# A change to a kernel

A Trainium2 kernel in raw Bass. Each change is traced through the code before it is run; then its result is given, and at the end why.

## The inputs

From the reference program:

~~~python
D_MODEL = 1024
BATCH = 1
SEQ = 256
DEPTH = 2
GRID_W = 64
NA_HEADS = 8
NA_HEAD_DIM = 64
NA_WIDTH = NA_HEADS * NA_HEAD_DIM
NA_KR_MAX = 8
NA_KW = 16
HY_WIDTH = 512
HY_SHORT = 3
HY_POS_BANDS = 16
HY_POS_DIM = 1 + 2 * HY_POS_BANDS
HY_FFN_HIDDEN = 64
HY_DECAY_TARGET = 1e-2
HY_FAST_PCT = 0.3
HY_SLOW_PCT = 1.5
HY_FILTER_SCALE = 0.03
N_BRANCHES = 2
IN_WIDTH = 3 * NA_WIDTH + 3 * HY_WIDTH + N_BRANCHES * D_MODEL
PEER_HEADS = 8
PEER_NKEYS = 128
PEER_N = PEER_NKEYS * PEER_NKEYS
PEER_DKEY = 256
PEER_TOPK = 16
PEER_CHUNK = 128
EPS = 1e-6
kernel_name = "hybrid_na_hyena_peer_encoder"
_drawn_inputs = setup_inputs
def setup_inputs(seed: int = 0) -> dict:
    key = jax.random.key(seed)
    ks = iter(jax.random.split(key, 32))
    def nrm(shape, scale):
        return jax.random.normal(next(ks), shape, jnp.float32) * scale
    return {
        "x": nrm((BATCH, SEQ, D_MODEL), 1.0),
        "norm1_g": 1.0 + nrm((DEPTH, D_MODEL), 0.02),
        "w_in": nrm((DEPTH, D_MODEL, IN_WIDTH), D_MODEL ** -0.5),
        "gate_b": nrm((DEPTH, N_BRANCHES, D_MODEL), 0.02),
        "na_q_g": 1.0 + nrm((DEPTH, NA_HEAD_DIM), 0.02),
        "na_k_g": 1.0 + nrm((DEPTH, NA_HEAD_DIM), 0.02),
        "na_rpb": nrm((DEPTH, NA_HEADS, 2 * NA_KR_MAX - 1, 2 * NA_KW - 1), 0.02),
        "hy_conv_w": nrm((DEPTH, HY_SHORT, 3 * HY_WIDTH), HY_SHORT ** -0.5),
        "hy_conv_b": nrm((DEPTH, 3 * HY_WIDTH), 0.02),
        "hy_w1": nrm((DEPTH, HY_POS_DIM, HY_FFN_HIDDEN), HY_POS_DIM ** -0.5),
        "hy_b1": nrm((DEPTH, HY_FFN_HIDDEN), 0.02),
        "hy_freq": 1.0 + nrm((DEPTH, HY_FFN_HIDDEN), 0.02),
        "hy_w2": nrm((DEPTH, HY_FFN_HIDDEN, HY_FFN_HIDDEN), HY_FFN_HIDDEN ** -0.5),
        "hy_b2": nrm((DEPTH, HY_FFN_HIDDEN), 0.02),
        "hy_w3": nrm((DEPTH, HY_FFN_HIDDEN, 2 * HY_WIDTH), HY_FILTER_SCALE * HY_FFN_HIDDEN ** -0.5),
        "hy_bias": nrm((DEPTH, HY_WIDTH), 1.0),
        "w_up_na": nrm((DEPTH, NA_WIDTH, D_MODEL), NA_WIDTH ** -0.5),
        "w_up_hy": nrm((DEPTH, HY_WIDTH, D_MODEL), HY_WIDTH ** -0.5),
        "w_out": nrm((DEPTH, D_MODEL, D_MODEL), D_MODEL ** -0.5),
        "norm2_g": 1.0 + nrm((DEPTH, D_MODEL), 0.02),
        "peer_wq": nrm((DEPTH, D_MODEL, PEER_HEADS * PEER_DKEY), D_MODEL ** -0.5),
        "peer_subkeys": nrm((DEPTH, PEER_HEADS, 2, PEER_NKEYS, PEER_DKEY // 2), (PEER_DKEY // 2) ** -0.5),
        "peer_u": nrm((DEPTH, PEER_N, D_MODEL), D_MODEL ** -0.5),
        "peer_v": nrm((DEPTH, PEER_N, D_MODEL), D_MODEL ** -0.5),
    }
def setup_inputs(seed=0):
    import zlib
    import numpy as np
    out = dict(_drawn_inputs(seed))
    spreads = {}
    factors = {'gate_b': 8.0,
     'na_q_g': 8.0,
     'na_k_g': 8.0,
     'na_rpb': 8.0,
     'hy_b1': 8.0,
     'hy_freq': 8.0,
     'hy_b2': 8.0,
     'norm2_g': 8.0,
     'peer_wq': 2.918,
     'peer_subkeys': 2.918,
     'peer_u': 3.248,
     'peer_v': 2.905}
    for name, (base, spread) in spreads.items():
        noise = np.random.default_rng([zlib.crc32(name.encode()), seed]).standard_normal(out[name].shape)
        drawn = base * np.exp(spread * noise) if base else spread * noise
        out[name] = __import__('jax').numpy.asarray(drawn.astype(out[name].dtype))
    for name, factor in factors.items():
        out[name] = (out[name] * factor).astype(out[name].dtype)
    return out
~~~

## The kernel

This version passes the check below. Parts that the changes do not touch are left out, as marked.

~~~python
import math
from contextlib import ExitStack
import numpy as np
import concourse.bass as bass
from concourse import mybir
from concourse.alu_op_type import AluOpType as ALU
P = 128
D = 1024
S = 256
DEPTH = 2
GRID_W = 64
ROWS = S // GRID_W
# ... lines 13 to 21 left out
NK = 128
TOPK = 16
EPS = 1e-6
KT = D // P
TT = S // P
# ... lines 27 to 30 left out
T_VT = T_U + NK
TILES = T_VT + NK
GROUPS = TILES // RING
# ... lines 34 to 41 left out
TOK = 4
# ... lines 43 to 63 left out
WEIGHT_SCALE = 2.0 ** 15
# ... lines 65 to 70 left out
        self.sem, self.per_layer = sem, per_layer
    def at(self, layer, count):
        return layer * self.per_layer + count
def encoder_kernel(nc, x_in, stream, subkeys, cols, ffn_cols, w1_in, w2_in, w3_in, skip_in, rpb_in,
                   pos_in, dft_in, decay_in, spread_in, mask_in, mats_in, iota_in, out):
    ctx = ExitStack()
    with ctx:
# ... lines 78 to 81 left out
        def sig(name, per_layer):
            return Signal(sem(name), per_layer)
# ... lines 84 to 86 left out
        xT = sb("xT", [P, KT, S])
# ... lines 88 to 99 left out
        cols_sb = sb("cols_sb", [P, DEPTH, N_COLS])
        half_gate_b = sb("half_gate_b", [P, DEPTH, 16])
# ... lines 102 to 110 left out
        bank = [ctx.enter_context(nc.psum_tensor(f"bank{i}", [P, 512], F32)) for i in range(8)]
# ... lines 112 to 174 left out
        s_rest = part(88, 2 * PH, NK)
        cand = part(96, PH, CANDS)
        cand_rest = part(104, PH, CANDS)
        pick = part(112, PH * TOPK, TOPK)
        top_s = part(120, 2 * PH, TOPK)
        top_i = part(121, 2 * PH, TOPK, dt=U32)
        top_if = part(122, PH, 2, TOPK)
        place_f = part(123, PH * TOPK)
        best_i = part(123.5, PH, TOPK, dt=U32)
        rank = part(124, 2, PH * TOPK, dt=U32)
        rank_f = part(125, 2, PH * TOPK)
        best_all = part(126, TT, PH * TOPK)
        expd = part(127, TT, PH * TOPK)
        slots = norm_tmp[:, :, :].rearrange("p a b -> p (a b)").rearrange("p (t c s) -> p t c s", t=TT, c=3)
        u_lo = norm_tmp[:, 0:2, :]
        q_lo = weighted_j[:, :, :, :, :, :].rearrange("p n a c k t -> p (n a c k t)").bitcast(F32)[
            :, 0:2 * S].rearrange("p (n t) -> p n t", n=2)
        keys_ps = bank[4][:, 0:NK]
        iota_ps = bank[4][:, NK:NK + TOPK]
        index_ps = bank[4][:, S:2 * S].rearrange("p (h s k) -> p h s k", s=2, k=TOPK)
        second_ps = bank[5][:, 0:PH * TOPK].rearrange("p (h k) -> p h k", k=TOPK)
        second_of_ps = bank[5][:, P:2 * P]
        weight_ps = bank[4][:, S:S + WEIGHT_PARTS * P]
        v_out = part(8, 4, 512)
        ms_ps, rms_ps = bank[4][:, 0:S], bank[4][:, S:2 * S]
        v_ms_ps, v_tmp_ps = bank[5][:, 0:TT], bank[5][:, TT:2 * TT]
        h_ps = [bank[6], bank[7]]
        mask_ps = bank[7][:, 0:S]
        attn_ps = [bank[7][:, 0:S]] * (NH // 2 - 1) + [bank[2][:, S:2 * S]]
        delta = [bank[2], bank[3], bank[4], bank[5]]
        fresh = [bank[6][:, n * S:(n + 1) * S] for n in range(2)]
        last_fresh = [bank[2 + n][:, 0:S] for n in range(2)]
        cols_in = sem("cols_in")
        eps_set = sem("eps_set")
        zeros_set = sem("zeros_set")
        head_loaded = [sem(f"head_loaded{tile}") for tile in range(AHEAD)]
        iota_in_sbuf = sem("iota_in_sbuf")
        mats_loaded = sem("mats_loaded")
        x_loaded = [sem(f"x_loaded{b}") for b in range(KT // 2)]
        net_in = sig("net_in", 16 * 4)
        taps_in = sig("taps_in", 16 * 4)
        tables_in = sig("tables_in", 16 * (1 + ROWS))
        table_in = sig("table_in", 16)
        dft_hi_ready = sig("dft_hi_ready", 1)
        dft_lo_ready = sig("dft_lo_ready", 1)
        filters_hi_ready = sig("filters_hi_ready", 4)
        filters_lo_ready = sig("filters_lo_ready", 4)
        z_hi_ready = sig("z_hi_ready", TT)
        z_lo_ready = sig("z_lo_ready", TT)
        subk_in = sig("subk_in", 16)
        ring_full = [sig(f"ring_full{s}", 16 * GROUPS) for s in range(RING)]
        hi_ready = sig("hi_ready", 2 * TILES)
        lo_ready = [sig(f"lo_ready{half}", TILES) for half in range(2)]
        tile_done = sig("tile_done", TILES)
        e_hi_ready = sig("e_hi_ready", NK)
        e_lo_ready = sig("e_lo_ready", NK)
        x_summed = sig("x_summed", KT // 2)
        x_kept = sig("x_kept", KT // 2)
        half_done = sig("half_done", 4)
        layer_chain = sem("layer_chain")
# ... lines 235 to 282 left out
        merged_sum = sig("merged_sum", KT)
        merged_hi_ready = sig("merged_hi_ready", KT)
        out_sum = sig("out_sum", KT)
        bias_ready = sig("bias_ready", 1)
        conv_done = sig("conv_done", 4)
        hyena_ready = sig("hyena_ready", 4)
        up_used = sig("up_used", 16)
        out_used = sig("out_used", 8)
        score_done = sig("score_done", 8)
        score_copied = sig("score_copied", 8)
        gelu_done = sig("gelu_done", NK)
        best_ready = sig("best_ready", 1)
        expd_ready = sig("expd_ready", 1)
        slots_ready = sig("slots_ready", 1)
        slotT_done = sig("slotT_done", TT)
        route_done = sig("route_done", 1)
        onehot_j_made = sig("onehot_j_made", TGROUPS)
        onehot_ready = sig("onehot_ready", TGROUPS)
        u_lo_ready = sig("u_lo_ready", LATE)
        u_sum = sig("u_sum", LATE)
        first_lo_ready = sig("first_lo_ready", ROUTED)
        first_sum = sig("first_sum", ROUTED)
        g_done = sig("g_done", TGROUPS)
        g_used = sig("g_used", TGROUPS)
        late_stored = sig("late_stored", LATE)
        v_sum = sig("v_sum", 1)
        early_sum = sig("early_sum", 1)
# ... lines 310 to 315 stand in the diff
        block = ctx.enter_context(nc.Block())
        @block.sync
        def _(sp):
            def load(n, slot):
                sp.dma_start(ring[:, slot, :], stream[bass.ds(n, 1), :, :].rearrange("a p n -> (a p) n")
                             ).then_inc(ring_full[slot].sem, 16)
            def refill(turn, slot):
                for half in range(2):
                    sp.wait_ge(lo_ready[half].sem, turn * RING + (slot + 1 - RING))
                load(turn * RING + slot, slot)
            def layer_loads(l):
                at = slice(l, l + 1)
                def small(signal, dst, src):
                    sp.dma_start(dst, src).then_inc(signal.sem, 16)
                def offsets(r):
                    qt, p0 = r // 2, (r % 2) * GRID_W
                    small(tables_in, bias[p0:p0 + GRID_W, qt, :, :].rearrange("c h s -> c (h s)"),
                          rpb_in[at, r, :, :, :, :].rearrange("a c h k n -> (a c) (h k n)"))
                if l:
                    sp.wait_ge(x_summed.sem, x_summed.at(l - 1, 1))
                small(net_in, w1[0:POS, :], w1_in[at].rearrange("a p n -> (a p) n"))
                small(net_in, pos[0:POS, :, :], pos_in)
                small(net_in, ffn_col[:, 0:3], ffn_cols[at].rearrange("a p n -> (a p) n"))
                small(net_in, w2, w2_in[at].rearrange("a p n -> (a p) n"))
                def taps(slot):
                    if slot == 0:
                        small(taps_in, spread, spread_in)
# ... lines 343 to 357 left out
                    for slot in (2 * (r % 2), 2 * (r % 2) + 1):
                        refill(l * GROUPS + 3 + r // 2, slot)
                        if slot % 2 == 0:
                            offsets(r)
                with sp.Fori(l * GROUPS + 5, (l + 1) * GROUPS) as turn:
                    for slot in range(RING):
                        refill(turn, slot)
            def load_x(b):
                two = slice(2 * b, 2 * b + 2)
                sp.dma_start(xT[:, two, :], x_in[:, two, :]).then_inc(x_loaded[b], 16)
            def load_half(tile, half):
                columns = slice(half * HT, (half + 1) * HT)
                sp.dma_start(ring[:, tile, columns], stream[tile:tile + 1, :, columns].rearrange("a p n -> (a p) n")
                             ).then_inc((head_loaded[tile], ring_full[tile].sem)[half], 16)
            load_half(0, 0)
            load_x(0)
            load_half(1, 0)
            load_x(1)
            load_x(2)
            load_half(0, 1)
            load_x(3)
            load_half(1, 1)
            sp.dma_start(iota[:, :], iota_in).then_inc(iota_in_sbuf, 16)
            sp.dma_start(mats[:, :, :], mats_in).then_inc(mats_loaded, 16)
            load(2, 2)
            load(3, 3)
            for l in range(DEPTH):
                layer_loads(l)
# ... lines 386 to 396 stand in the diff
                part_ = 2 * (tile % AHEAD) + half
                eng.tensor_tensor(w_lo[:, part_, :], ring[:, tile % RING, half * HT:(half + 1) * HT],
                                  w_hi[:, part_, :].bitcast(F32), ALU.subtract).then_inc(lo_ready[half].sem, 1)
        @block.gpsimd
        def _(pool):
            def low_half(l, tile, half, nr):
                pool.wait_ge(hi_ready.sem, hi_ready.at(l, nr))
                part_ = 2 * (tile % AHEAD) + half
                pool.tensor_tensor(w_lo[:, part_, :], ring[:, tile % RING, half * HT:(half + 1) * HT],
                                   w_hi[:, part_, :].bitcast(F32), ALU.subtract).then_inc(lo_ready[half].sem, 1)
            def pool_layer(l):
                if l:
                    pool.wait_ge(layer_chain, l)
                for half in range(2):
                    for tile in range(AHEAD):
                        low_half(l, tile, half, AHEAD * half + tile + 1)
                for tile in range(AHEAD, RING):
                    low_parts(pool, l, 0, tile)
                with pool.Fori(1, EXP_TILE // RING) as i:
                    for s in range(RING):
                        low_parts(pool, l, i, s)
                for tile in range(EXP_TILE // RING * RING, EXP_TILE):
                    low_parts(pool, l, 0, tile)
                low_parts(pool, l, 0, EXP_TILE, [1])
                pool.wait_ge(lo_ready[0].sem, lo_ready[0].at(l, EXP_TILE + 1))
                with pool.Fori((EXP_TILE + 1) // RING, POOL_TILES // RING) as i:
                    for s in range(RING):
                        low_parts(pool, l, i, s)
# ... lines 425 to 441 left out
            for l in range(DEPTH):
                pool_layer(l)
        @block.scalar
        def _(act):
            steps = [0]
            def high_wait(l, i, tile):
                slot = ring_full[tile % RING]
                act.wait_ge(slot.sem, slot.at(l, i * 16 + 16 * (tile // RING + 1)))
                if tile >= AHEAD:
                    act.wait_ge(tile_done.sem, tile_done.at(l, i * RING + (tile + 1 - AHEAD)))
            def high_half(tile, half):
                nc.scalar.activation(w_hi[:, 2 * (tile % AHEAD) + half, :],
                                     ring[:, tile % RING, half * HT:(half + 1) * HT], ACT.Copy
# ... lines 455 to 460 left out
            def act_layer(l):
# ... lines 462 to 478 left out
                def copy_tile(tile, m, dst):
                    tile_wait(tile)
                    nc.scalar.activation(dst, bank[m % 4][:, 0:S], ACT.Copy).then_inc(tile_copied.sem, 1)
                def raw_high(n, k, src):
                    gain = (C_G1, C_G2)[n - 1]
                    nc.scalar.activation(raw_hi[n][:, k, :], src, ACT.Copy,
                                         scale=col[:, gain + k:gain + k + 1]).then_inc(raw_hi_ready.sem, 1)
                def x_pair(b):
                    if l:
                        return delta[b][:, :]
                    return xT[:, 2 * b:2 * b + 2, :].rearrange("p a t -> p (a t)")
                def raw_high_pair(b):
                    if l:
                        act.wait_ge(x_summed.sem, x_summed.at(l - 1, b + 1))
                    else:
                        act.wait_ge(x_loaded[b], 16)
                    for j in range(2):
                        raw_high(1, 2 * b + j, x_pair(b)[:, j * S:(j + 1) * S])
                def square_pair(b):
                    if l:
                        act.wait_ge(raw_ready.sem, raw_ready.at(l, 2 * b + 2))
                        if b < 2:
                            act.wait_ge(sum_by_act.sem, sum_by_act.at(l - 1, b + 2))
                    if b >= 2:
                        act.wait_ge(sq_used.sem, sq_used.at(l, b - 1))
                    nc.scalar.activation(bank[6 + b % 2][:, :], x_pair(b), ACT.Square).then_inc(sq_ready.sem, 1)
# ... lines 505 to 514 left out
                def norm_high(n, pairs):
                    for b in pairs:
                        act.wait_ge(h_made.sem, h_made.at(l, (n - 1) * (KT // 2) + b + 1))
                        nc.scalar.activation(act_hi[:, 2 * b:2 * b + 2, :].rearrange("p a t -> p (a t)"),
                                             h_ps[b % 2][:, :], ACT.Copy).then_inc(h_hi_ready.sem, 1)
# ... lines 520 to 530 left out
                def second_half(tile):
# ... lines 532 to 534 left out
                    if l:
                        act.wait_ge(tile_done.sem, tile_done.at(l - 1, TILES - AHEAD + tile + 1))
                    high_half(tile, 1)
                def next_halves(tile, between):
# ... lines 539 to 543 left out
                    act.wait_ge(tile_done.sem, tile_done.at(l, tile - 1))
# ... lines 545 to 558 left out
                else:
                    act.wait_ge(eps_set, 1)
                    load_table(ACT.Copy)
# ... lines 562 to 581 left out
                for m in range(8):
# ... lines 583 to 586 left out
                    nc.scalar.activation(qk_raw[:, m, :], bank[m % 4][:, 0:S], ACT.Copy)
# ... lines 588 to 593 left out
                def sine(n, dst):
                    act.wait_ge(arg_ready.sem, arg_ready.at(l, n))
                    nc.scalar.activation(dst, arg, ACT.Sin).then_inc(sin_done.sem, 1)
# ... lines 597 to 604 left out
                for tt in range(TT):
                    nc.scalar.activation(v_tok[:, tt, :], bank[6 + tt][:, :], ACT.Copy,
                                         scale=v_rms[:, 2, tt:tt + 1]).then_inc(v_ready.sem, 1)
                sine(2, h2)
                act.wait_ge(table_in.sem, table_in.at(l, table_in.per_layer))
                nc.scalar.activation(dft_hi, dft[:, 0:2, :, :], ACT.Copy).then_inc(dft_hi_ready.sem, 1)
                for n in range(4):
                    hyena_in(n)
                for n in range(4):
                    act.wait_ge(filters_ready.sem, filters_ready.at(l, n + 1))
                    nc.scalar.activation(filters_hi[:, n, :], filters[:, n // TT, n % TT, :], ACT.Copy
# ... lines 616 to 618 left out
                for ri in range(2):
                    act.wait_ge(spec_done.sem, spec_done.at(l, 2 * ri + 1))
                    nc.scalar.activation(even_part[:, ri, :], bank[4 + 2 * ri][:, :], ACT.Copy
# ... lines 622 to 624 left out
                def gate(m):
                    tile_wait(T_GATE + m)
                    nc.scalar.activation(gates[:, m, :], bank[m % 4][:, 0:S], ACT.Tanh, scale=0.5,
# ... lines 628 to 637 left out
                def keep_even(ri):
                    act.wait_ge(zf_done.sem, zf_done.at(l, 2 * ri + 1))
                    nc.scalar.activation(z_even[:, ri, :], bank[4 + 2 * ri][:, :], ACT.Copy
# ... lines 641 to 648 left out
                for h in range(NH):
                    gate(2 * h)
                    act.wait_ge(pT_done.sem, pT_done.at(l, h + 1))
                    nc.scalar.activation(probs_T[:, h % 2, :, :], bank[6][:, :].rearrange(
                        "p (k q) -> p k q", k=TT), ACT.Copy).then_inc(pT_ready.sem, 1)
# ... lines 654 to 660 left out
                    if h == NH - 2:
                        for tt in range(TT):
                            act.wait_ge(zt_done.sem, zt_done.at(l, tt + 1))
                            nc.scalar.activation(z_hi[:, tt, :], bank[4 + tt][:, :], ACT.Copy
                                                 ).then_inc(z_hi_ready.sem, 1)
                keep_even(1)
                def merged_high(m):
                    act.wait_ge(merged_sum.sem, merged_sum.at(l, m + 1))
                    dst = act_hi[:, m, :] if m < 4 else merged_hi[:, m - 4, :]
                    nc.scalar.activation(dst, bank[m % 4][:, S:2 * S], ACT.Copy).then_inc(merged_hi_ready.sem, 1)
                def mixed_high(ct):
                    act.wait_ge(mixed_made.sem, mixed_made.at(l, ct + 1))
                    nc.scalar.activation(act_hi[:, 4 + ct, :].rearrange("p (t e) -> p e t", e=TT),
                                         bank[4 + ct][:, 0:S].rearrange("p (e t) -> p e t", e=TT), ACT.Copy
# ... lines 675 to 698 left out
                def query_low(w, s, first=False):
                    act.wait_ge(tile_done.sem, tile_done.at(l, w * RING + (T_WQ + s + 1)))
                    if not first:
                        act.wait_ge(q_sum.sem, q_sum.at(l, w * RING + (s - 1)))
                    nc.scalar.activation(q_lo[:, s % 2, :], bank[s % 4][:, S:2 * S], ACT.Copy
# ... lines 704 to 720 left out
                for n in range(8):
                    tt, g = n // 4, n % 4
                    act.wait_ge(score_done.sem, score_done.at(l, n + 1))
                    nc.scalar.activation(s_all[:, tt, g * 512:(g + 1) * 512], bank[4 + g][:, :], ACT.Copy
                                         ).then_inc(score_copied.sem, 1)
                def first_low(i, n):
                    act.wait_ge(tile_done.sem, tile_done.at(l, i * RING + (T_U + n + 1)))
                    nc.scalar.activation(first_lo[:, n % RING, :], bank[n % 4][:, S:2 * S], ACT.Copy
# ... lines 729 to 739 left out
                def expert_high(i, n):
                    nc.scalar.activation(e_hi[:, n % AHEAD, :], experts[:, bass.ds(i * RING + n, 1), :].rearrange(
                        "p a t -> p (a t)"), ACT.Copy).then_inc(e_hi_ready.sem, 1)
                def late_gelu(i, n, to=fresh):
                    act.wait_ge(tile_done.sem, tile_done.at(l, i * RING + (T_U + ROUTED + n + 1)))
                    nc.scalar.activation(u_lo[:, n % 2, :], bank[n % 2][:, S:2 * S], ACT.Copy
# ... lines 746 to 800 left out
                def v_parts(i, n):
                    act.wait_ge(tile_done.sem, tile_done.at(l, i * RING + (T_VT + n + 1)))
                    expert_high(i, n + AHEAD)
                    high_parts(l, i, T_VT + n + AHEAD)
                for n in range(RING):
                    if n == 1:
                        act.wait_ge(late_stored.sem, late_stored.at(l, LATE))
                    v_parts(0, n)
                with act.Fori(0, NK // RING - 2) as i:
                    for s in range(RING):
                        v_parts(i, RING + s)
                v_parts(0, NK - RING)
                last = TILES - 1
                act.wait_ge(ring_full[last % RING].sem, ring_full[last % RING].at(l, 16 * (last // RING + 1)))
                act.wait_ge(half_done.sem, half_done.at(l, 3))
                high_half(last, 0)
                act.wait_ge(tile_done.sem, tile_done.at(l, last - 1))
                expert_high(0, NK - 1)
                high_half(last, 1)
            def sum_copy(l, half, tt):
                if half and l == DEPTH - 1:
                    act.wait_ge(early_sum.sem, early_sum.at(l, 1))
                elif half:
                    act.wait_ge(tile_done.sem, tile_done.at(l, TILES))
                else:
                    act.wait_ge(v_sum.sem, v_sum.at(l, 1))
                nc.scalar.activation(v_out[:, 2 * half + tt, :], bank[4 + 2 * half + tt][:, :], ACT.Copy,
                                     scale=1.0 / WEIGHT_SCALE).then_inc(sum_by_act.sem, 1)
            for l in range(DEPTH):
# ... lines 830 to 835 stand in the diff
            V = nc.vector
            V.memset(eps_col[:, :], EPS).then_inc(eps_set, 1)
            V.memset(w_rest[:, :], 0.0).then_inc(zeros_set, 1)
            def dve_layer(l):
                col = cols_sb[:, min(l, DEPTH - 1), :]
                def link(ins):
                    count[0] += 1
                    ins.then_inc(dve_chain, 1)
                    dve.wait_ge(dve_chain, count[0])
                def refine(tmp, src, t, y, n):
                    y0 = tmp[0:n, 1, :]
                    link(V.reciprocal(y0, tmp[0:n, 0, :]))
                    link(V.scalar_tensor_tensor(t, src, EPS, y0, ALU.add, ALU.mult))
                    link(V.scalar_tensor_tensor(t, t, -0.5, y0, ALU.mult, ALU.mult))
                    return V.scalar_tensor_tensor(y, t, 1.5, y0, ALU.add, ALU.mult)
                def raw_low(n, k, src):
                    gain = (C_G1, C_G2)[n - 1]
                    V.scalar_tensor_tensor(raw_lo[n][:, k, :], src, col[:, gain + k:gain + k + 1],
                                           raw_hi[n][:, k, :].bitcast(F32), ALU.mult, ALU.subtract
                                           ).then_inc(raw_ready.sem, 1)
                def add_squares(nr, total, squares):
                    dve.wait_ge(sq_ready.sem, sq_ready.at(l, nr + 1))
                    if nr in (0, KT // 2):
                        ins = V.tensor_copy(total, squares)
                    else:
                        dve.wait_ge(sq_used.sem, sq_used.at(l, nr))
                        ins = V.tensor_tensor(total, total, squares, ALU.add)
# ... lines 863 to 867 left out
                def make_h(n, b):
# ... lines 869 to 871 left out
                    for j in range(2):
                        k = 2 * b + j
                        ins = V.scalar_tensor_tensor(h_ps[b % 2][:, j * S:(j + 1) * S], xT[:, k, :],
                                                     col[:, gain + k:gain + k + 1], rms_ps, ALU.mult, ALU.mult)
                    ins.then_inc(h_made.sem, 1)
                def h_low(n, b):
                    dve.wait_ge(h_hi_ready.sem, h_hi_ready.at(l, (n - 1) * (KT // 2) + b + 1))
                    two = slice(2 * b, 2 * b + 2)
                    V.tensor_tensor(act_lo[:, two, :].rearrange("p a t -> p (a t)"), h_ps[b % 2][:, :],
                                    act_hi[:, two, :].bitcast(F32).rearrange("p a t -> p (a t)"),
# ... lines 882 to 900 left out
                    link(V.tensor_copy(attn_hi[:, p, :], attn_ps[p]))
                    V.tensor_tensor(attn_lo[:, p, :], attn_ps[p], attn_hi[:, p, :].bitcast(F32), ALU.subtract
                                    ).then_inc(attn_ready.sem, 1)
                def sine_argument(n, b):
                    dve.wait_ge(ffn_done.sem, ffn_done.at(l, n))
                    link(V.tensor_scalar(arg, bank[5][:, 0:P], ffn_col[:, b:b + 1], ffn_col[:, 1:2],
                                         ALU.add, ALU.mult))
                    link(V.tensor_scalar(turns, arg, 1.0 / (2.0 * math.pi), MAGIC, ALU.mult, ALU.add))
                    link(V.tensor_scalar(turns, turns, MAGIC, None, ALU.subtract))
                    link(V.scalar_tensor_tensor(arg, turns, -TWO_PI_HI, arg, ALU.mult, ALU.add))
                    link(V.scalar_tensor_tensor(arg, turns, -TWO_PI_LO, arg, ALU.mult, ALU.add))
                    V.tensor_scalar(arg, arg, PI_BELOW, -PI_BELOW, ALU.min, ALU.max
                                    ).then_inc(arg_ready.sem, 1)
                def sum_copy():
                    dve.wait_ge(v_sum.sem, v_sum.at(l - 1, 1))
                    V.tensor_scalar(v_out[:, 1, :], bank[5][:, :], 1.0 / WEIGHT_SCALE, None, ALU.mult
                                    ).then_inc(sum_by_dve.sem, 1)
                def x_pair(b):
                    return xT[:, 2 * b:2 * b + 2, :].rearrange("p a t -> p (a t)")
                def add_delta(b, dst):
                    dve.wait_ge(delta_done.sem, delta_done.at(l - 1, b + 1))
                    V.tensor_tensor(dst, delta[b][:, :], x_pair(b), ALU.add).then_inc(x_summed.sem, 1)
                def raw_low_pair(b):
                    for j in range(2):
                        dve.wait_ge(raw_hi_ready.sem, raw_hi_ready.at(l, 2 * b + 2 if l else 2 * b + j + 1))
                        src = delta[b][:, j * S:(j + 1) * S] if l else xT[:, 2 * b + j, :]
                        raw_low(1, 2 * b + j, src)
                if l == DEPTH:
# ... lines 929 to 940 stand in the diff
                    sum_copy()
                for b0 in (0, 2):
                    for b in (b0, b0 + 1):
                        if l:
                            add_delta(b, delta[b][:, :])
                    for b in (b0, b0 + 1):
                        raw_low_pair(b)
                for b in range(KT // 2):
                    add_squares(b, pair_sum, bank[6 + b % 2][:, :])
                    if l:
                        V.tensor_copy(x_pair(b), delta[b][:, :]).then_inc(x_kept.sem, 1)
                dve.wait_ge(sq_used.sem, sq_used.at(l, KT // 2))
                V.tensor_tensor(norm_tmp[:, 1, :], norm_tmp[:, 0, :], norm_tmp[:, 1, :], ALU.add
                                ).then_inc(sum_ready.sem, 1)
                V.memset(u_pad[:, :, 0:1], 0.0)
                V.memset(u_pad[:, :, S + 1:S + 2], 0.0)
                inverse_rms(1)
                link(V.reciprocal(v_rms[:, 1, :], v_rms[:, 0, :]))
                link(V.scalar_tensor_tensor(v_tmp_ps, v_ms_ps, EPS, v_rms[:, 1, :], ALU.add, ALU.mult))
                link(V.scalar_tensor_tensor(v_tmp_ps, v_tmp_ps, -0.5, v_rms[:, 1, :], ALU.mult, ALU.mult))
                V.scalar_tensor_tensor(v_rms[:, 2, :], v_tmp_ps, 1.5, v_rms[:, 1, :], ALU.add, ALU.mult
                                       ).then_inc(v_scale_ready.sem, 1)
                normalised(1, lambda s: None)
                def normalise_qk(n):
                    dve.wait_ge(spread_done.sem, spread_done.at(l, n + 1))
                    gain = C_QG if n < 2 else C_KG
                    V.scalar_tensor_tensor(qk_n[:, 2 * n:2 * n + 2, :].rearrange("p a t -> p (a t)"),
                                           qk_raw[:, 2 * n:2 * n + 2, :].rearrange("p a t -> p (a t)"),
# ... lines 969 to 989 left out
                V.tensor_tensor(w3_sd[:, 0, :], w3[:, 0, :], w3[:, 1, :], ALU.add)
# ... lines 991 to 997 left out
                for n in range(4):
# ... lines 999 to 1001 left out
                    if n == 0:
                        link(ins)
                        ins = V.tensor_tensor(filters[0:1, 0, 0, :], filters[0:1, 0, 0, :],
                                              skip[0:1, :], ALU.add)
# ... lines 1006 to 1014 left out
                for h in range(NH):
                    ins = V.tensor_tensor(bias[:, :, h, :], bias[:, :, h, :],
                                          mask_ps.unsqueeze(1).to_broadcast([P, TT, S]), ALU.add)
                ins.then_inc(bias_ready.sem, 1)
                dve.wait_ge(bias_ready.sem, bias_ready.at(l, 1))
                for ri in range(2):
# ... lines 1021 to 1023 left out
                    V.tensor_tensor(spectrum[:, ri, 0, :], even, odd, ALU.add)
                    first, second = (odd, even) if ri else (even, odd)
                    V.tensor_tensor(spectrum[:, ri, 1, :], first, second, ALU.subtract).then_inc(spec_ready.sem, 1)
                def conv(n):
                    dve.wait_ge(tile_copied.sem, tile_copied.at(l, 8 + n + 1))
                    w = C_CW + 3 * n
                    link(V.tensor_scalar(u[:, n, :], u_pad[:, n, 1:S + 1], col[:, w + 1:w + 2],
                                         col[:, C_CB + n:C_CB + n + 1], ALU.mult, ALU.add))
                    link(V.scalar_tensor_tensor(u[:, n, :], u_pad[:, n, 0:S], col[:, w:w + 1], u[:, n, :],
                                                ALU.mult, ALU.add))
                    link(V.scalar_tensor_tensor(u[:, n, :], u_pad[:, n, 2:S + 2], col[:, w + 2:w + 3], u[:, n, :],
                                                ALU.mult, ALU.add))
                def head_scores(h):
                    dve.wait_ge(scores_done.sem, scores_done.at(l, h + 1))
                    link(V.scalar_tensor_tensor(scores[:, h % 2, :, :],
                                                bank[4 + h % 2][:, :].rearrange("p (a t) -> p a t", a=TT),
                                                HD ** -0.5, bias[:, :, h, :], ALU.mult, ALU.add))
# ... lines 1041 to 1080 left out
                def mixed_halves(ri):
# ... lines 1082 to 1084 left out
                    link(V.tensor_tensor(first, z_even[:, ri, :], second, ALU.add))
# ... lines 1086 to 1094 left out
                def times_spectrum(f, re_out, im_out):
# ... lines 1096 to 1099 left out
                    link(V.tensor_tensor(im_out, prod[:, f, 1, :], im, ALU.add))
                def fold_spectrum():
                    for ri in range(2):
                        first, second = prod[:, 0, ri, :], bank[5 + 2 * ri][:, :]
                        V.tensor_tensor(spec_y[:, ri, ri, :], first, second, ALU.add)
# ... lines 1105 to 1110 left out
                def up_product(m):
                    if m % 2:
                        dve.wait_ge(tile_done.sem, tile_done.at(l, T_UP + m // 2 + 1))
                    else:
                        dve.wait_ge(up_half.sem, up_half.at(l, m // 2 + 1))
                def gated_attention(m):
                    up_product(m)
                    V.scalar_tensor_tensor(merged[:, m, :], gates[:, m, :], 1.0, bank[m % 4][:, 0:S],
                                           ALU.add, ALU.mult).then_inc(up_used.sem, 1)
                def gated_sum(m):
                    up_product(8 + m)
                    top = bank[m % 4][:, S:2 * S]
                    link(V.scalar_tensor_tensor(top, gates[:, 8 + m, :], 1.0, bank[m % 4][:, 0:S],
                                                ALU.add, ALU.mult))
                    V.tensor_tensor(top, top, merged[:, m, :], ALU.add).then_inc(merged_sum.sem, 1)
# ... lines 1126 to 1166 left out
                for m in range(8):
                    dve.wait_ge(tile_done.sem, tile_done.at(l, T_OUT + m + 1))
                    mid = bank[4 + m % 4][:, 0:S]
                    V.scalar_tensor_tensor(mid, mid, 0.5, xT[:, m, :], ALU.mult, ALU.add
# ... lines 1171 to 1173 left out
                    V.tensor_copy(xT[:, m, :], mid).then_inc(out_used.sem, 1)
                    add_squares(KT // 2 + m, norm_tmp[:, 1, :], bank[2 + m % 2][:, 0:S])
                inverse_rms(2)
                def add_query(w, s):
                    dve.wait_ge(q_lo_ready.sem, q_lo_ready.at(l, w * RING + (s + 1)))
                    q_ps = bank[s % 4][:, 0:S]
                    V.tensor_tensor(q_ps, q_ps, q_lo[:, s % 2, :], ALU.add).then_inc(q_sum.sem, 1)
# ... lines 1181 to 1194 left out
                def sum_first():
# ... lines 1196 to 1199 left out
                    V.tensor_tensor(u_ps, u_ps, first_lo[:, n % RING, :], ALU.add).then_inc(first_sum.sem, 1)
# ... lines 1201 to 1206 left out
                for tt in range(TT):
# ... lines 1208 to 1222 left out
                    for a0, a1, n, at in ((0, FULL, TOPK, 0), (FULL, TOPK, SHORT, FULL * TOPK)):
                        grid = [P, PH, a1 - a0, n]
                        link(V.tensor_tensor(cand[:, :, at:at + (a1 - a0) * n].rearrange("p h (a b) -> p h a b", b=n),
                                             sides[:, :, 0, a0:a1].unsqueeze(3).to_broadcast(grid),
                                             second_ps[:, :, 0:n].unsqueeze(2).to_broadcast(grid), ALU.add))
# ... lines 1228 to 1244 left out
                    link(V.scalar_tensor_tensor(first_of, second_of, -short_at / SHORT, first_of, ALU.add, ALU.max))
                    link(V.tensor_scalar(second_of_ps, first_of, -float(SHORT), -short_at, ALU.mult, ALU.add))
                    link(V.scalar_tensor_tensor(second_of_ps, first_of, -float(TOPK), second_of_ps,
                                                ALU.mult, ALU.max))
                    link(V.tensor_tensor(second_of, second_of_ps, place_f[:, :], ALU.add))
# ... lines 1250 to 1252 left out
                    for side in range(2):
# ... lines 1254 to 1261 left out
                        link(V.tensor_reduce(slots[:, tt, side, :], pick[:, :, :], AX, ALU.add))
# ... lines 1263 to 1273 left out
                link(V.tensor_reduce(den[:, 0:16], expd_v, AX, ALU.add))
                link(V.reciprocal(den[:, 16:32], den[:, 0:16]))
                for tt in range(TT):
                    ins = V.scalar_tensor_tensor(
                        slots[:, tt, 2, :].rearrange("p (h k) -> p h k", k=TOPK),
                        expd[:, tt, :].rearrange("p (h k) -> p h k", k=TOPK), WEIGHT_SCALE,
# ... lines 1280 to 1293 left out
                for tt in range(TT):
                    dve.wait_ge(slotT_done.sem, slotT_done.at(l, tt + 1))
                    cols_ = slice(tt * P, (tt + 1) * P)
# ... lines 1297 to 1331 left out
                def weight_experts(i, n):
                    dve.wait_ge(g_done.sem, g_done.at(l, i * RING + (n + 1)))
                    dve.wait_ge(late_stored.sem, late_stored.at(l, i * RING + 1))
                    tokens = bass.ds(i * (RING * TOK) + n * TOK, TOK)
                    w = experts[:, :, tokens]
                    V.tensor_tensor(w, w, bank[ROUTE_BANKS[n]][:, :].rearrange("p (t j) -> p j t", t=TOK),
                                    ALU.mult).then_inc(g_used.sem, 1)
                def add_parts(i, n):
                    dve.wait_ge(u_lo_ready.sem, u_lo_ready.at(l, i * RING + (n + 1)))
                    u_ps = bank[n % 2][:, 0:S]
                    V.tensor_tensor(u_ps, u_ps, u_lo[:, n % 2, :], ALU.add).then_inc(u_sum.sem, 1)
# ... lines 1343 to 1382 left out
                for n in range(TILES - RING + AHEAD, TILES):
                    low_parts(V, l, 0, n, [0])
                V.drain().then_inc(layer_chain, 1)
            for l in range(DEPTH + 1):
                dve_layer(l)
        @block.tensor
        def _(pe):
            T = nc.tensor
            def pe_layer(l):
# ... lines 1392 to 1421 left out
                def wide_tile(out_, i, tile, both, wait=None, mirrored=False, grouped=0):
# ... lines 1423 to 1446 left out
                    ins.then_inc(tile_done.sem, 1)
# ... lines 1448 to 1451 left out
                def project(tile, m, wait=None, parts=(act_hi, act_lo)):
                    if m >= 4:
                        pe.wait_ge(tile_copied.sem, tile_copied.at(l, m - 3))
                    contract(bank[m % 4][:, 0:S], 0, tile, wait=wait, parts=parts).then_inc(tile_done.sem, 1)
# ... lines 1456 to 1467 left out
                def spread_scales():
                    for i in range(2):
                        for j in range(4):
                            rows = slice(j * QUAD, (j + 1) * QUAD)
# ... lines 1472 to 1485 left out
                def first_second_halves():
# ... lines 1487 to 1505 left out
                    for tile in range(AHEAD):
                        for k in ks[2:]:
                            ins = row_parts(tile, w_hi, raw_lo[1], k, raw_ready)
                        ins.then_inc(tile_done.sem, 1)
                def first_low_rows(tile, half):
# ... lines 1511 to 1514 left out
                    ins.then_inc((half_done, tile_done)[half].sem, 1)
# ... lines 1516 to 1545 left out
                for n in range(4):
# ... lines 1547 to 1555 left out
                    for half in range(2):
                        parts_ready(0, T_V + n, half)
                        k, part_ = 2 * n + half, 2 * (n % AHEAD) + half
                        for tt in range(TT):
                            tokens = slice(tt * P, (tt + 1) * P)
                            T.matmul(bank[6 + tt][:, :], raw_hi[1][:, k, tokens], w_hi[:, part_, :],
                                     start=(k == 0), stop=False)
                            T.matmul(bank[6 + tt][:, :], raw_hi[1][:, k, tokens], w_lo[:, part_, :],
                                     start=False, stop=False)
                            ins = T.matmul(bank[6 + tt][:, :], raw_lo[1][:, k, tokens], w_hi[:, part_, :],
                                           start=False, stop=(k == KT - 1))
                    ins.then_inc(tile_done.sem, 1)
                    if n == 3:
                        pe.wait_ge(arg_ready.sem, arg_ready.at(l, 1))
                        pe.wait_ge(sin_done.sem, sin_done.at(l, 1))
                        for e in range(TT):
                            rows = slice(e * FFN, (e + 1) * FFN)
# ... lines 1573 to 1586 left out
                for n in range(4):
                    sd, e = n // TT, n % TT
                    rows = slice(e * FFN, (e + 1) * FFN)
# ... lines 1590 to 1604 left out
                def head_pair(p):
                    if p:
                        pe.wait_ge(scores_ready.sem, scores_ready.at(l, 2 * p))
                    for qt in range(TT):
                        for j in range(2):
                            rows = slice(j * HD, (j + 1) * HD)
# ... lines 1611 to 1663 left out
                def up(n, wait=None):
                    for j in (0, 1):
# ... lines 1666 to 1677 left out
                        ins.then_inc((up_half, tile_done)[j].sem, 1)
# ... lines 1679 to 1695 left out
                for k in range(4):
                    pe.wait_ge(hyena_ready.sem, hyena_ready.at(l, k + 1))
                    for j in (0, 1):
                        ins = product(bank[(8 + j) % 4][:, 0:S], T_UP + 4, 4 * j + k, 4 + k, k == 0, k == 3)
                        if k == 3:
                            ins.then_inc((up_half, tile_done)[j].sem, 1)
# ... lines 1702 to 1721 left out
                for m in range(8):
# ... lines 1723 to 1732 left out
                    ins.then_inc(tile_done.sem, 1)
# ... lines 1734 to 1768 left out
                def v_tile(i, n):
# ... lines 1770 to 1777 left out
                    ins.then_inc(tile_done.sem, 1)
# ... lines 1779 to 1816 left out
            def v_half(n, half, first, last):
                part_ = 2 * (n % AHEAD) + half
                for tt in range(TT):
                    tokens = slice(tt * P, (tt + 1) * P)
                    for w_, e_ in ((w_hi, e_hi), (w_lo, e_hi), (w_hi, e_lo)):
                        ins = T.matmul(bank[4 + 2 * half + tt][:, :], e_[:, n % AHEAD, tokens], w_[:, part_, :],
# ... lines 1823 to 1832 left out
                                 start=False, stop=False, skip_group_check=True)
                pe.wait_ge(e_lo_ready.sem, e_lo_ready.at(l, NK))
                for tt in range(TT):
                    ins = T.matmul(bank[4 + tt][:, :], e_lo[:, slot, tt * P:(tt + 1) * P], w_hi[:, part_, :],
                                   start=False, stop=True, skip_group_check=True)
                return ins
            def v_last(l, n, half):
                if half == 0:
                    (pe.wait_ge(e_lo_ready.sem, e_lo_ready.at(l, n + 1)) if n < NK - 1 else
                     pe.wait_ge(e_hi_ready.sem, e_hi_ready.at(l, n + 1)))
                pe.wait_ge(lo_ready[half].sem, lo_ready[half].at(l, T_VT + n + 1))
                ins = v_half(n, half, False, n == NK - 1) if half or n < NK - 1 else last_first_half(l)
                if half:
                    ins.then_inc(tile_done.sem, 1)
                else:
                    ins.then_inc((half_done if n < NK - 1 else v_sum).sem, 1)
            def turn_sums(l, half):
                both = l == DEPTH - 1
                pe.wait_ge(sum_by_act.sem, sum_by_act.at(l, 1 + (half if both else 2 * half)))
                pe.wait_ge(sum_by_dve.sem, sum_by_dve.at(l, 1 + (half if both else 0)))
                for ct in range(4):
                    for tt in range(TT):
                        at = (ct % 2) * S + tt * P
                        ins = T.transpose(delta[2 * half + ct // 2][:, at:at + P],
                                          v_out[:, 2 * half + tt, ct * P:(ct + 1) * P], identity)
                    if ct % 2:
                        ins.then_inc(delta_done.sem, 1)
# ... lines 1860 to 1875 stand in the diff
            for l in range(DEPTH):
                pe_layer(l)
            turn_sums(DEPTH - 1, 0)
            v_last(DEPTH - 1, NK - 1, 1)
            final_turns(DEPTH - 1)
def constants():
    f32 = np.float32
    t = np.linspace(0.0, 1.0, S, dtype=f32)[:, None]
    w = (2.0 * math.pi * np.arange(S, dtype=f32)[:, None] / S).astype(f32)
    f = np.linspace(1e-4, BANDS - 1, BANDS, dtype=f32)[None, :]
    pos = np.concatenate([t, np.cos(f * w), -np.sin(f * w)], axis=-1).astype(f32)
    lo, hi = math.log(1e-2) / 1.5, math.log(1e-2) / 0.3
    deltas = np.linspace(lo, hi, HW, dtype=f32)
    decay = np.exp(-t * np.abs(deltas)[None, :]).astype(f32)
    freq = np.arange(S) + 0.5
    freq[S // 2:] = freq[S // 2:][::-1]
    theta = np.outer(np.arange(S), freq) * (2.0 * math.pi / (2 * S))
    ahead = np.stack([np.cos(theta), -np.sin(theta)]).reshape(2, P, TT, S).transpose(0, 2, 1, 3)
    half = np.stack([np.cos(theta.T), -np.sin(theta.T)])[:, 0:P].reshape(2, P, P, TT) / S
    back = np.zeros((2, TT, P, S))
    back[:, :, :, 0:P] = half.transpose(0, 3, 1, 2)
    dft = np.concatenate([ahead, back]).astype(f32).transpose(2, 0, 1, 3)[:, :, :, 0:P]
    c = np.arange(GRID_W)
    c0 = np.clip(c - KW // 2, 0, GRID_W - KW)
    inside = (c[None, :] >= c0[:, None]) & (c[None, :] < c0[:, None] + KW)
    mask = np.tile(np.where(inside, 0.0, -1e30).astype(f32), (2, ROWS))
    heads, spread = np.zeros((P, P)), np.zeros((P, 2, P))
    for half in range(2):
        lanes = slice(half * HD, (half + 1) * HD)
# ... lines 1905 to 1926 left out
def kernel(**inputs):
# ... lines 1928 to 1931 left out
    for l in range(DEPTH):
        tiles += layer_stream(l, *(a[n] for n in ("w_in", "w_up_na", "w_up_hy", "w_out", "peer_wq",
                                                  "peer_u", "peer_v")))
    def column(v):
        return v.reshape(DEPTH, -1, P).transpose(0, 2, 1)
    def twice(v):
        return np.concatenate([v, v], axis=1)
    gate_b = a["gate_b"].reshape(DEPTH, 2 * D)
    taps = a["hy_conv_w"].reshape(DEPTH, 3, 12, P).transpose(0, 3, 2, 1).reshape(DEPTH, P, 36)
# ... lines 1941 to 1949 left out
    arrays = {
        "x_in": a["x"][0].T.reshape(KT, P, S).transpose(1, 0, 2),
        "stream": np.concatenate(tiles, axis=0),
        "subkeys": a["peer_subkeys"].reshape(DEPTH, 2 * PH, NK, P).transpose(0, 3, 1, 2),
        "cols": cols.transpose(1, 0, 2),
        "ffn_cols": twice(np.stack([a["hy_b1"], a["hy_freq"], a["hy_b2"]], axis=2)),
        "w1_in": a["hy_w1"], "w2_in": twice(a["hy_w2"]), "w3_in": twice(a["hy_w3"].reshape(DEPTH, FFN, 2, HW)),
# ... lines 1957 to 1967 left out
~~~

## The check

Each version is built for the chip and then run in the instruction-level simulator with its race detector on. The run must end, and the outputs must be finite and agree with the reference within bounds. A version can fail by a data race, a semaphore race, a deadlock, NaN or inf, wrong values, a read of memory that it has not written, or a refusal by the build. The simulator fills memory that was never written with NaN and refuses most reads of bytes that still belong to an earlier tile.

## Change 1, to the kernel above

~~~diff
--- before.py
+++ after.py
@@ -310,6 +310,7 @@
         sum_by_act = sig("sum_by_act", 3)
         sum_by_dve = sig("sum_by_dve", 1)
         delta_done = sig("delta_done", 4)
+        early_turned = sig("early_turned", 0)
         act_chain = sem("act_chain")
         dve_chain = sem("dve_chain")
         stored = sem("stored")
@@ -386,11 +387,16 @@
                 if l + 1 < DEPTH:
                     for slot in range(RING):
                         refill((l + 1) * GROUPS, slot)
-            for b in range(KT // 2):
+            def store(n, b, tokens):
                 two = slice(2 * b, 2 * b + 2)
-                sp.wait_ge(x_summed.sem, x_summed.at(DEPTH - 1, b + 1))
-                sp.dma_start(out[:, two, :], xT[:, two, :]).then_inc(stored, 16)
-            sp.wait_ge(stored, 16 * (KT // 2))
+                sp.wait_ge(x_summed.sem, x_summed.at(DEPTH - 1, n))
+                sp.dma_start(out[:, two, tokens], xT[:, two, tokens]).then_inc(stored, 16)
+            store(1, 0, slice(0, S))
+            store(2, 1, slice(0, S))
+            for tt in range(TT):
+                for b in (2, 3):
+                    store(1 + 2 * tt + b, b, slice(tt * P, (tt + 1) * P))
+            sp.wait_ge(stored, 16 * 6)
         def low_parts(eng, l, i, tile, halves=(0, 1)):
             for half in halves:
                 eng.wait_ge(hi_ready.sem, hi_ready.at(l, i * (2 * RING) + (2 * tile + half + 1)))
@@ -830,6 +836,10 @@
                 act_layer(l)
             sum_copy(DEPTH - 1, 0, 0)
             sum_copy(DEPTH - 1, 1, 0)
+            act.wait_ge(tile_done.sem, tile_done.at(DEPTH - 1, TILES))
+            for j in range(2):
+                nc.scalar.activation(v_out[:, 3, j * S:(j + 1) * S], bank[7][:, j * S:(j + 1) * S], ACT.Copy,
+                                     scale=1.0 / WEIGHT_SCALE).then_inc(sum_by_act.sem, 1)
         @block.vector
         def _(dve):
             count = [0]
@@ -929,12 +939,16 @@
                     sum_copy()
                     add_delta(0, x_pair(0))
                     add_delta(1, x_pair(1))
-                    dve.wait_ge(tile_done.sem, tile_done.at(l - 1, TILES))
-                    for j in range(2):
-                        V.tensor_scalar(v_out[:, 3, j * S:(j + 1) * S], bank[7][:, j * S:(j + 1) * S],
-                                        1.0 / WEIGHT_SCALE, None, ALU.mult).then_inc(sum_by_dve.sem, 1)
-                    add_delta(2, x_pair(2))
-                    add_delta(3, x_pair(3))
+                    for tt in range(TT):
+                        for b in (2, 3):
+                            if tt:
+                                dve.wait_ge(delta_done.sem, delta_done.at(l - 1, b + 1))
+                            else:
+                                dve.wait_ge(early_turned.sem, b - 1)
+                            dst = xT[:, 2 * b:2 * b + 2, tt * P:(tt + 1) * P]
+                            turned_sum = delta[b][:, :].rearrange("p (a t) -> p a t", a=2)
+                            V.tensor_tensor(dst, turned_sum[:, :, tt * P:(tt + 1) * P], dst, ALU.add
+                                            ).then_inc(x_summed.sem, 1)
                     return
                 pair_sum = norm_tmp[:, 0:2, :].rearrange("p a t -> p (a t)")
                 if l:
@@ -1860,16 +1874,12 @@
             def final_turns(l):
                 for tt in range(TT):
                     for b in (2, 3):
-                        if tt == 0:
-                            pe.wait_ge(sum_by_act.sem, sum_by_act.at(l, 2))
-                        else:
-                            pe.wait_ge(sum_by_dve.sem, sum_by_dve.at(l, b))
+                        pe.wait_ge(sum_by_act.sem, sum_by_act.at(l, 2 + (b - 1) * tt))
                         for j in range(2):
                             at = j * S + tt * P
                             ins = T.transpose(delta[b][:, at:at + P],
                                               v_out[:, 2 + tt, (2 * b - 4 + j) * P:(2 * b - 3 + j) * P], identity)
-                        if tt:
-                            ins.then_inc(delta_done.sem, 1)
+                        ins.then_inc((early_turned, delta_done)[tt].sem, 1)
             pe.wait_ge(zeros_set, 1)
             for _ in range(WARM):
                 T.matmul(bank[0][:, 0:P], w_rest[:, :], w_rest[:, :], start=True, stop=True)
~~~

### Trace

1. The diff, hunk by hunk.
- Hunk 1 adds the semaphore `early_turned`, per_layer 0.
- Hunk 2 (SP) replaces four stores by six: two whole pairs, then four token halves of pairs 2 and 3, waiting on `x_summed` counts 1 to 6; the final wait becomes `stored` >= 96.
- Hunk 3 (ACT) adds a wait on `tile_done` and two copies from `bank[7]` into `v_out[:, 3, :]`, each incrementing `sum_by_act`.
- Hunk 4 (DVE) removes the same two copies, their `tile_done` wait and two `sum_by_dve` increments, and splits the adds of pairs 2 and 3 by token half, reading `delta[2]` = `bank[4]` and `delta[3]` = `bank[5]`, waiting on `early_turned` (tt = 0) or `delta_done` (tt = 1).
- Hunk 5 (PE) makes `final_turns` wait on `sum_by_act` only, and increment `early_turned` for tt = 0, `delta_done` for tt = 1.

2. Counts of `sum_by_act`, with l = 1 and base 3. `sum_copy(1, 0, 0)` gives 4, `sum_copy(1, 1, 0)` gives 5, the new copies give 6 (j = 0) and 7 (j = 1). The waits `sum_by_act.at(l, 2 + (b - 1) * tt)` are: (tt 0, b 2) 5; (tt 0, b 3) 5; (tt 1, b 2) 6; (tt 1, b 3) 7. Does each match the data read? For tt = 1, b = 2 the transposes read `v_out[:, 3, 0:256]`, written by copy j = 0 (value 6); b = 3 reads columns 256:512, copy j = 1 (value 7). For tt = 0 they read `v_out[:, 2, :]`, value 5. The count passes per_layer 3 only in the last layer, where no later base exists. All increments come from ACT, so each value has one source. The counts hold.

3. The moved read of `bank[7]`. ACT waits `tile_done.at(DEPTH - 1, TILES)`, the value the removed DVE line waited on; it is raised by the last matmul of `v_last(DEPTH - 1, NK - 1, 1)`, which stands before `final_turns` and waits only on `lo_ready`. No cycle arises: PE needs value 4 in `turn_sums(1, 0)` and value 5 after `v_last`, and both copies precede the new wait on ACT. PE writes banks 4 and 5 afterwards, not bank 7. A fp32 PSUM read with an immediate scale into SBUF is legal for ACT. The two copies touch disjoint columns of `v_out`. The removed `tile_done` wait on DVE guarded only the removed copies.

4. `sum_by_dve` after the removal. With base 1, DVE's `sum_copy()` gives 2. `turn_sums(1, 0)` waits `sum_by_dve.at(l, 1 + 0)` = 2. The removed increments 3 and 4 were awaited only by the removed branch of `final_turns`, so no wait is left unmet.

5. `x_summed` and the stores, base 4. `add_delta(0)` gives 5, `add_delta(1)` gives 6, then (0, 2) 7, (0, 3) 8, (1, 2) 9, (1, 3) 10. The stores wait n = 1, 2, then `1 + 2 * tt + b` = 3, 4, 5, 6, that is 5 to 10, in the same order. Store (0, 2) reads `xT[:, 4:6, 0:128]` while add (1, 2) writes `xT[:, 4:6, 128:256]`: disjoint bytes. The six regions of `out` are disjoint and cover it. `stored` is awaited only at its full 96. Shapes: `dst` is [128, 2, 128], and `turned_sum[:, :, tt * P:(tt + 1) * P]` is [128, 2, 128] at columns `j * S + tt * P`, which agrees with `at`. One PSUM input per add is legal.

6. The data order of the new adds. `early_turned` reaches 1 after the transposes of (0, 2) and 2 after (0, 3); DVE waits `b - 1` = 1 and 2. `delta_done`, base 4: `turn_sums(1, 0)` gives 5 and 6, (1, 2) gives 7, (1, 3) gives 8; DVE waits `delta_done.at(l - 1, b + 1)` = 7 and 8. The Trainium skill, "TensorE: Matmul & The Clock Gate", states that matmuls complete in program order, so the increment on j = 1 covers j = 0. Every add reads columns already written. The values would be right if the bank were quiet.

7. Is the bank quiet? The accesses to `bank[4]` run as follows.
- PE (0, 2) writes columns 0:128 and 256:384, then `early_turned` = 1.
- DVE (0, 2) passes `dve.wait_ge(early_turned.sem, b - 1)` and reads columns 0:128 and 256:384 on all 128 partitions; it signals only `x_summed` = 7.
- PE (0, 3) writes `bank[5]`, then `early_turned` = 2.
- PE (1, 2) passes `sum_by_act` >= 6 and writes `bank[4]` columns 128:256 and 384:512 on all 128 partitions.
The whole of `final_turns` is printed, and its only wait is on `sum_by_act`. Could that wait carry DVE's progress? ACT raises 6 after `tile_done` alone; its tail has no wait on `x_summed` count 7 or on any DVE signal later than the add. So PE's write (1, 2) neither follows nor precedes DVE's read (0, 2): DVE's read waits on `early_turned` = 1, which is raised before that write. The same holds for `bank[5]`: DVE (0, 3) reads after `early_turned` = 2, PE (1, 3) writes after `sum_by_act` = 7, with no edge between them.

8. Do disjoint columns save it? The Trainium skill, "PSUM — Partial Sum Buffer", states that two engines on one bank and 32-partition quadrant at once collide even when the columns differ, and that the guard must be by bank and quadrant, not by address. Both accesses span all four quadrants. Before the change, `add_delta(2)` waited `delta_done` = 7, raised after the last write to `bank[4]`, and `add_delta(3)` waited 8, after the last write to `bank[5]`; that was the guard, and for the tt = 0 halves it is gone. The pair is an unordered PE write and DVE read of one bank.

9. Remaining places. The waits before PE (0, 2) overwrites `bank[4]` are unchanged: `turn_sums` waited on the copies out of banks 4 and 5. ACT reading `bank[7]` beside DVE on banks 2 to 5 is a different bank. No space grows beyond one semaphore; the total number of semaphores cannot be formed, as those lines are left out.

10. Weighing. The counts, shapes and operands close, no cycle of waits appears, and nothing reads unwritten bytes. The one fault is the missing order of step 7, absent on every schedule, met first on `bank[4]` between DVE's add (0, 2) and PE's transposes (1, 2), then on `bank[5]`. The forecast is that the race detector reports this PSUM bank conflict as a data race.

Verdict before the run: it fails with a data race (chance of passing: 12 in 100).

### Result

The version failed with a data race.

~~~text
PsumBankConflict: PSUM bank conflict (core 0): DVE READ(bank4) and the earlier PE WRITE(bank4) both use PSUM bank 4, partitions 0-31, and nothing orders them: the earlier instruction is PE instruction #11699 and engine DVE is only synchronized with PE instructions through #11695.
Prior Instruction I-11782 :  PE Matmult out=[dt.float32@bank4_set+384:[[512, 128], [1, 128]]] in=[dt.float32@mats_set:[[384, 128], [1, 128]], dt.float32@arena_set+3712:[[32768, 128], [1, 128]]] start_tensor_calc=True stop_tensor_calc=True is_transpose=True tile_size=(128, 128) tile_position=(0, 0)  update:S[delta_done]++1
Current Instruction I-6278 : DVE TensorTensor wait:S[early_turned]>=1 out=[dt.float32@xT_set+1024:[[2048, 128], [256, 2], [1, 128]]] in=[dt.float32@bank4_set:[[512, 128], [256, 2], [1, 128]], dt.float32@xT_set+1024:[[2048, 128], [256, 2], [1, 128]]] op=AluOpType.add  update:S[x_summed]++1
~~~

## Trying a fix

Step 7 found this. PE #11699, writing `bank4_set+384` and updating `delta_done`, is the j = 1 transpose of (1, 2). DVE's add (0, 2) waits only for `early_turned` >= 1, raised by #11695. A wait on `x_summed` before each tt = 1 write supplies the order for banks 4 and 5.

~~~diff
--- before.py
+++ after.py
@@ -1876,4 +1876,6 @@
                     for b in (2, 3):
                         pe.wait_ge(sum_by_act.sem, sum_by_act.at(l, 2 + (b - 1) * tt))
+                        if tt:
+                            pe.wait_ge(x_summed.sem, x_summed.at(l, b + 1))
                         for j in range(2):
                             at = j * S + tt * P
~~~

With base 4, PE waits for 7 before rewriting bank 4 and for 8 before bank 5, the counts raised by DVE's adds (0, 2) and (0, 3). Those adds need only `early_turned` 1 and 2, already raised, so no cycle arises. No semaphore or space is added. A miscount could deadlock, and the conflict could have hidden a later fault, but both seem unlikely. Chance of passing: 93 in 100.

The patched version passed the check.

The pass confirms that the order was what was missing; the patched version was not run on a chip. It cures the fault: each tt = 1 write follows DVE's read of its own bank, at 7 and 8. What it gives up is the overlap of PE's tt = 1 transposes with the tt = 0 add on the same bank; the transposes of (1, 2) may still run beside the add (0, 3), which reads the other bank. "Those adds need only `early_turned` 1 and 2" leaves out `delta_done` 5 and 6, awaited earlier on DVE and already raised by `turn_sums`.

## Why change 1 failed

The rule comes from the Trainium skill, "PSUM — Partial Sum Buffer": two engines on one bank and quadrant at once collide even on disjoint columns. In the passing kernel `add_delta(2, ...)` and `add_delta(3, ...)` waited for `delta_done` 7 and 8, each raised after the last write to its bank. A chip would be harmed too when the two overlap: an error status and mostly wrong reads.

The trace in hindsight. Step 7 decided it by listing the accesses to `bank[4]` and finding no wait that carries DVE's progress to PE; step 8 supplied the bank rule and named the lost guard. Step 3 did not argue that `v_out[:, 3, :]` is free when ACT writes it. That the last `tile_done` increment in `v_last` brings the count to TILES rests partly on lines left out. Step 9 left the semaphore total open; the build accepted it, and the patched version, with the same ACT copies, passed. The second conflict, on `bank[5]`, was never reported, as the run ended at the first; in the patched version the same added line guards it with count 8.

To carry over. When a read of a PSUM result is moved earlier by splitting it into column halves, list every later access by another engine to that bank, TensorE's writes first, and look for a wait in either direction; disjoint columns do not separate two engines in the same bank and 32-partition quadrant.
